# A change to a kernel

A Trainium2 kernel in raw Bass. Each change is traced through the code before it is run; then its result is given, and at the end why.

## The inputs

From the reference program:

~~~python
D_MODEL = 1024
BATCH = 1
SEQ = 256
DEPTH = 4
CTX_LEN = 256
GRID_W = 64
N_MIXERS = 3
WIDTH = D_MODEL
POOL_WINDOWS = (2, 4, 8, 16)
N_POOL_GROUPS = 4
POOL_GROUP = WIDTH // N_POOL_GROUPS
HEAD_DIM = 64
N_HEADS = WIDTH // HEAD_DIM
WIN_ROWS_MAX = 8
WIN_COLS = 16
CONV_WIDTH = 3
EPS = 1e-6
N_POOL_LAYERS = (DEPTH + 2) // 3
N_NA_LAYERS = (DEPTH + 1) // 3
N_CONV_LAYERS = DEPTH // 3
DEPTH_2 = 2
CHUNK = 64
D_HEAD = 64
QBLOCK = 128
ROPE_THETA = 10000.0
A_HEADS = 4
A_DV = 2 * D_HEAD
B_HEADS = 8
B_LOOKBACK = 8
B_BAND = (B_LOOKBACK + 1) * CHUNK
B_MAX_REL = 256
B_REL_SIZE = CHUNK + B_MAX_REL
C_HEADS = 4
C_DV = 2 * D_HEAD
N_BRANCH = 3
D_FF = 2816
A_QK = A_HEADS * 2 * D_HEAD
A_V = A_HEADS * A_DV
B_QKV = B_HEADS * D_HEAD
C_QK = C_HEADS * D_HEAD
C_V = C_HEADS * C_DV
SPLITS = (A_QK, A_QK, A_V, B_QKV, B_QKV, B_QKV, C_QK, C_QK, C_V, C_V, N_BRANCH * D_MODEL)
IN_COLS = sum(SPLITS)
_drawn_inputs = setup_inputs
def setup_inputs(seed=0):
    out = dict(first_inputs(seed))
    for name, value in second_inputs(seed + 1).items():
        if name != "x":
            out[name + "_2"] = value
    return out
def setup_inputs(seed=0):
    import zlib
    import numpy as np
    out = dict(_drawn_inputs(seed))
    spreads = {}
    factors = {'norm_g': 2.746,
     'na_rpb': 8.0,
     'conv_db': 8.0,
     'ffn1_norm_2': 3.905,
     'a_q_norm_2': 7.157,
     'a_k_norm_2': 6.998,
     'a_lambda_k1_2': 3.426,
     'a_subln_2': 13.165,
     'b_q_norm_2': 8.0,
     'b_k_norm_2': 8.0,
     'c_out_norm_2': 6.845,
     'ffn2_norm_2': 3.981,
     'b_rel_bias_2': 3.465}
    for name, (base, spread) in spreads.items():
        noise = np.random.default_rng([zlib.crc32(name.encode()), seed]).standard_normal(out[name].shape)
        drawn = base * np.exp(spread * noise) if base else spread * noise
        out[name] = __import__('jax').numpy.asarray(drawn.astype(out[name].dtype))
    for name, factor in factors.items():
        out[name] = (out[name] * factor).astype(out[name].dtype)
    return out
~~~

## The kernel

This version passes the check below. Parts that the changes do not touch are left out, as marked.

~~~python
from contextlib import ExitStack
import concourse.bass as bass
from concourse import mybir
F32 = mybir.dt.float32
F32R = mybir.dt.float32r
ALU = mybir.AluOpType
ACT = mybir.ActivationFunctionType
AX = mybir.AxisListType
P = 128
D = 1024
SEQ = 256
NT = SEQ // P
KC = D // P
EPS = 1e-6
DEPTH = 4
HD = 64
GRID_W = 64
NA_HEADS = 16
RPB_C = 31
RPB_HEAD = 15 * RPB_C
LAYERS = 2
FF = 2816
FF_PAIRS, FF_REST = 5, 256
# ... lines 24 to 30 left out
ADA_COLS = 6
ADA_FIRST = 4
ADA_PAIRED = 10
ADA_ORDER = (0, 2, 1, 3) + tuple(range(4, DEPTH * ADA_COLS))
ADA_AT = {"p0_in": {5: 4, 7: 5, 9: 6, 11: 7, 13: 8, 15: 9},
          "na_in": {5: 10, 7: 11, 9: 12, 11: 13, 13: 14, 15: 15, 17: 16, 19: 17},
          "cv_in": {5: 18, 9: 19, 13: 20, 26: 21}, "p3_in": {5: 22, 11: 23}}
ADA_SUMMED = (5, 7, 9) + tuple(range(10, DEPTH * ADA_COLS))
# ... lines 39 to 42 left out
C_COND, C_FFN1, C_MIX, C_FFN2, C_PSCALE, C_DW, C_DB, C_ADAB, C_NORMG = 0, 16, 32, 48, 64, 80, 104, 112, 208
NCOL = 240
AQ, AK, AV, BQ, BK, BV, CQ, CK, CV, CG, GATES = 0, 512, 1024, 1536, 2048, 2560, 3072, 3328, 3584, 4096, 4608
NA_COLS, NA_CTX, CTX_RES = 4096, 8192, 12288
POOL_COLS = 2048
# ... lines 48 to 50 left out
NA_ROW = 7680
# ... lines 52 to 64 left out
MIX_TURNS = ((AK, 4), (AK + 256, 6), (AQ, 0), (AQ + 256, 2), (BK, 12), (BK + 256, 14), (BQ, 8), (BQ + 256, 10), (CK, 18), (CQ, 16))
MIX_TURN_AT = {11: (0, 1), 13: (2, 3), 17: (4, 5), 19: (6, 7), 31: (8, 9)}
MIX_UNITS, MIX_SOFT, MIX_FIRST = 10, 8, 16
MIX_Y = {1: (41, 4, 8, 12), 0: (45, 6, 0, 4), 2: (49, 4, 16, 20)}
MERGED_BANK = (0, 1, 4, 5)
# ... lines 70 to 77 stand in the diff
G0, B0, GN = {}, {}, {}
_g = _b = 0
for _name, _ng, _nb in PLAN:
    G0[_name], B0[_name], GN[_name] = _g, _b, _ng
# ... lines 82 to 85 left out
def ada_of(stage, n):
    return {g - 4 * n: a for g, a in ADA_AT.get(stage, {}).items() if g // 4 == n}
# ... lines 88 to 90 left out
    def one(self, what):
        self.n += 1
        self.marks[self.name, what] = self.n
        return 1
    def count(self, what):
        return self.marks.get((self.name, what), 1)
def on(base, step, i):
    return base if i is None else i * step + base
def free(ap, dims, at=0):
    return bass.AP(ap.tensor, ap.offset + at, [list(ap.ap[0])] + [list(d) for d in dims])
def program(nc, I, out, marks):
    na_rows = nc.dram_tensor("na_rows", (GRID_W, NA_ROW), F32, kind="Internal").ap()
    rel_rows = nc.dram_tensor("rel_rows", (LAYERS, P, REL_PITCH), F32, kind="Internal").ap()
    with ExitStack() as ctx:
        def sb(name, shape, dt=F32):
            return ctx.enter_context(nc.sbuf_tensor(name, shape, dt))
        def sem(name):
            return ctx.enter_context(nc.semaphore(name))
# ... lines 109 to 121 stand in the diff
        na_mask = sb("na_mask", [P, SEQ])
        cols = sb("cols", [P, NCOL])
        mods = sb("mods", [P, DEPTH * 24, 2])
        gains = sb("gains", [P, DEPTH, 2, KC])
# ... lines 126 to 129 left out
        mix_cols = sb("mix_cols", [P, 8])
        lam = sb("lam", [P, 8])
        stat = sb("stat", [P, 64])
# ... lines 133 to 142 stand in the diff
        ada_in = [[sem(f"ada_in{u}{k}") for k in range(4)] for u in range(2)]
        ada_used, ada_turned, ada_read = sem("ada_used"), sem("ada_turned"), sem("ada_read")
# ... lines 145 to 147 left out
        group_used = sem("group_used")
        acc_free = [sem("acc_free0"), sem("acc_free1")]
        param_in, x_in, ctx_in, const_in = sem("param_in"), sem("x_in"), sem("ctx_in"), sem("const_in")
        bias_in = [sem("bias_in0"), sem("bias_in1")]
        scratch_in, rel_in = sem("scratch_in"), sem("rel_in")
        bias_masked = sem("bias_masked")
        table_in = sem("table_in")
# ... lines 155 to 157 left out
        pe_done, act_done, dve_done = sem("pe_done"), sem("act_done"), sem("dve_done")
        pe_s, act_s, dve_s, part_s = (Signal(x, n, marks) for x, n in ((pe_done, "pe"), (act_done, "act"), (dve_done, "dve"), (ada_part, "part")))
        def reads(b, i=None):
            return on(b // 2 + 2, 1, i)
# ... lines 162 to 169 left out
        def ada_sum(a, c, dims, at=0):
            return free(qt[:, 0:1, 0:1], dims, 16 * SEQ + 2 * P + (c if conditions(a) > 1 else a % 2) * 512 + at)
        def ada_bank(b, n, tiles):
            return bank_of_tile(b - 1, 3 - n if tiles > NT else 3)
        def bank_of_tile(b, t):
            return 2 * (b % 2) + t % 2 + 4 * (t // 2)
        def qk_lo_at(chunk):
            base, width = ((0, NA_COLS), (D, NA_COLS), (NA_CTX, 2048))[chunk // 8]
# ... lines 178 to 181 left out
        def qk_lo_pair(k):
            o, width = qk_lo_at(2 * k)
# ... lines 184 to 186 left out
        def na_rows_of(u, dims, at=0):
            where, o = ((full, 0), (full, 1024), (proj, CTX_RES))[u % 3]
# ... lines 189 to 202 left out
            return (1, 0, 1)[j // 4]
        def hidden_ready(engine, name, l, j):
# ... lines 205 to 211 stand in the diff
            else:
                engine.wait_ge(pe_done, pe_s.count(("sum", stage, t, nb)))
        def x_made(engine, stage, t, nb):
            if t == 1:
                engine.wait_ge(acc_free[(B0[stage] + nb) % 2], reads(B0[stage] + nb))
            else:
                engine.wait_ge(dve_done, dve_s.count(("x", stage, t, nb)))
# ... lines 219 to 226 left out
        def end_of(stage):
            return G0[stage] + GN[stage] - 1
        def pj(col, n, width, t=None, at=0, p0=0, p1=P):
            base = proj[p0:p1, 0:1]
            if t is None:
                return free(base, [[width, NT], [1, n]], at + col)
            return free(base, [[1, n]], at + t * width + col)
        block = ctx.enter_context(nc.Block())
        @block.sync
        def _(sp):
# ... lines 237 to 245 left out
            def ada_weights(a):
                v = I["ada_w"][ADA_ORDER[a] // ADA_COLS].rearrange("(c p) n -> p c n", p=P)
                for k in range(4):
                    before = a - 2 if a <= ADA_PAIRED else a - 1
# ... lines 250 to 408 left out
        def _(act):
            parts = [0]
            def split(n, i=None):
                for _ in range(n):
                    s = parts[0]
                    g = s
                    if g >= GROUPS:
                        return
                    act.wait_ge(raw_in[g % SLOTS], on(16 * (g // SLOTS + 1), 16, i))
                    act.activation(w_hi[:, g % SLOTS, :], raw[:, g % SLOTS, :],
                                   ACT.Copy).then_inc(hi_done, 1)
                    parts[0] += 1
            def load(dst, src, s):
                act.dma_start(dst, src).then_inc(s, 16)
# ... lines 423 to 434 left out
            def rms(key, t, src):
# ... lines 436 to 438 left out
                act.activation(rstat[:, t:t + 1], stat[:, t:t + 1], ACT.Sqrt, bias=eps[:],
                               scale=1.0 / D).then_inc(act_done, act_s.one(("rms", key, t)))
            def stream(t):
                return x_res[:, t, :] if t < NT else free(proj[:, 0:1], [[1, D]], CTX_RES + (t - NT) * D)
            def rms_halves(key, prev, t):
# ... lines 444 to 449 left out
                act.activation(rstat[:, t:t + 1], stat[:, 2 * t + 1:2 * t + 2], ACT.Sqrt, bias=stat[:, 8 + t:9 + t],
                               scale=1.0 / D).then_inc(act_done, act_s.one(("rms", key, t)))
# ... lines 452 to 506 left out
            def after_half(key, prev, k, gain):
# ... lines 508 to 510 left out
                rows_normed(key, 0)
                split(1)
# ... lines 513 to 525 stand in the diff
                    o = s * 1024 + nb * 512
# ... lines 527 to 533 stand in the diff
                        load(free(qt[:, 0:1, 0:1], [[1, D]]), bass.AP(I["final_g"].tensor, 0, [[0, P], [1, D]]), final_gain_in)
# ... lines 535 to 574 stand in the diff
                               ACT.Copy, scale=0.125 if k < 4 else 1.0).then_inc(act_done, act_s.one(("qk_hi", "na", k)))
            def na_z_high(k):
                act.wait_ge(dve_done, dve_s.count(("na_z", k)))
                act.wait_ge(group_used, end_of("na_in") + 1)
                act.activation(xt_hi[0][:, 2 * k:2 * k + 2, :], ps[:, NA_Z_BANK[k], :].rearrange("p (c n) -> p c n", c=2),
                               ACT.Copy).then_inc(act_done, act_s.one(("xhi", "naz", 0, k)))
            def na_gate(n):
                g = G0["na_in"] + 4 * n
                act.wait_ge(group_used, g + 4)
                act.activation(pj(3 * D + (n - 6) * 512, 512, NA_COLS), ps[:, 0:2, :], ACT.Tanh,
                               scale=0.5).then_inc(act_done, act_s.one(("na_tanh", n)))
# ... lines 586 to 708 left out
                def pair_of(n):
                    return ps[:, 2 * ((b + n) % 2):2 * ((b + n) % 2) + 2, :]
# ... lines 711 to 887 left out
        def _(pe):
            held, turned = {}, set()
            def read_out(bank):
                if bank in held:
                    reader, what = held.pop(bank)
                    pe.wait_ge(reader.sem, reader.count(what))
            def mm3(o, t, chunk, hi, lo, start, stop, s=None):
                s, at = t // 2 if s is None else s, slice((t % 2) * P, (t % 2 + 1) * P)
                h, c = xt_hi[s][:, chunk, at], xt_lo[s][:, chunk, at]
                pe.matmul(o, h, hi, start=start, stop=False)
                pe.matmul(o, h, lo, start=False, stop=False)
                return pe.matmul(o, c, hi, start=False, stop=stop)
            def bank_of(b, t):
                return 2 * (b % 2) + t % 2 + 4 * (t // 2)
            def weights(g, i=None):
                pe.wait_ge(lo_done, on(g + 1, 8, i))
                return g % SLOTS
            def ada_products(a, bank):
                for k in range(4):
                    pe.wait_ge(ada_in[ada_place(a)][k], ada_loads(a))
                    for c in range(2):
                        m = 2 * k + c
                        for j in range(4):
                            last = pe.matmul(ps[32 * j:32 * j + 32, bank, 0:P], cond[:, m, :],
                                             free(ada_slot(k, a), [[P, 4], [1, 32]], c * 512 + 32 * j), start=m == 0, stop=m == KC - 1)
                    last.then_inc(ada_used, 1)
            def ada_total(a, bank):
                n = conditions(a)
                pe.wait_ge(ada_used, 4 * a + 4)
                for j in range(4):
                    for c in range(n):
                        last = pe.matmul(ps[32 * j:32 * j + 32, bank, 0:P], pick[:, 1 - c:33 - c], ada_sum(a, c, [[P, 4], [1, 32]], 32 * j),
                                         start=c == 0, stop=c == n - 1)
                last.then_inc(ada_totalled, 1)
# ... lines 922 to 1034 left out
            def blocks(stage, n, nw, key, tiles=(0, 1)):
                g, b = G0[stage], B0[stage]
                ada = [ada_of(stage, j) for j in range(n)]
# ... lines 1038 to 1055 left out
            def last_chunks(stage, key, k0, k1, tiles, place, then, buf=None):
                g, b = G0[stage], B0[stage]
                turn_at = k0 + (1 if stage[0] in "fm" else 2)
                for t in tiles:
                    for nb in range(2):
                        for k in range(k0, k1):
# ... lines 1062 to 1066 left out
                                    x_made(pe, stage, 3, 1)
                                turn_tile(then, 0)
# ... lines 1069 to 1076 stand in the diff
                                last.then_inc(group_used, 1)
                        if t != tiles[-1] or nb == 0:
                            last.then_inc(pe_done, pe_s.one(("sum", stage, t, nb)))
            def turn(key, s, k, src, reader, first=0, bank=None):
                if bank is None:
                    bank = 4 + (k + first) % 4
                read_out(bank)
                for c in range(2):
                    for t in range(NT):
                        last = pe.transpose(ps[:, bank, c * SEQ + t * P:c * SEQ + (t + 1) * P], src(t, c), ident[:])
                last.then_inc(pe_done, pe_s.one(("tp", key, s, k)))
                held[bank] = reader
            def gates(key, l, s=0):
                for nb in range(2):
                    bank = gate_bank(key, s, nb)
                    read_out(bank)
                    for c in range(4):
                        col = mods[:, 24 * l + 16 + nb * 4 + c, s:s + 1]
                        last = pe.transpose(ps[:, bank, c * P:(c + 1) * P], free(col, [[0, P]]), ident[:])
                    last.then_inc(pe_done, pe_s.one(("gate", key, s, nb)))
# ... lines 1097 to 1115 stand in the diff
                                lo, hi = ((0, P + POOL_REACH), (P - POOL_REACH, SEQ))[t]
                                last = pe.matmul(ps[:, bank, c * SEQ + lo:c * SEQ + hi],
                                                 pj((2 * k + c) * P, P, POOL_COLS, t=t, at=s * 2 * POOL_COLS),
                                                 free(bias[:, 0:1], [[1, hi - lo]], k * 512 + t * SEQ + lo), start=t == 0, stop=t == 1,
# ... lines 1120 to 1158 stand in the diff
                                       w_lo[:, s, nb * 512:(nb + 1) * 512], k == 0, False)
                    if some[-1] == tiles[-1]:
# ... lines 1161 to 1172 stand in the diff
                    for k in range(4):
                        out_group(k, (2, 3))
                last_chunks(name + "_out", name + "z", 4, 8, (2, 3, 0, 1)[-2 * streams:], lambda k: k, "na" if streams > 1 else "f10")
# ... lines 1176 to 1396 left out
                        pe.wait_ge(reader.sem, reader.count(("qt", l, k)))
# ... lines 1398 to 1529 left out
        def _(dve):
# ... lines 1531 to 1537 left out
            dve.wait_ge(pe_done, pe_s.count("cols"))
            dve.tensor_copy(cols[:], ps[:, 4, 0:NCOL]).then_inc(dve_done, dve_s.one("cols"))
            dve.wait_ge(dve_done, dve_s.count("cols"))
            dve.wait_ge(act_done, act_s.count("cond"))
            def ada_block(a, bank):
                n, to = conditions(a), 4 * ADA_ORDER[a]
                if a in ADA_SUMMED:
                    dve.wait_ge(ada_totalled, ADA_SUMMED.index(a) + 1)
                else:
                    dve.wait_ge(ada_used, 4 * a + 4)
                if a > 1:
                    dve.wait_ge(ada_read, a - 1)
                dve.transpose(ps[:, bank, P:2 * P], ps[:, bank, 0:P]).then_inc(ada_turned, 1)
# ... lines 1551 to 1557 stand in the diff
                for c in range(n):
                    for m in range(KC):
                        k, half = m // 2, m % 2
                        w, scale = ada_slot(k, a)[:, half * 512:(half + 1) * 512], cond[:, m, c:c + 1]
                        if half == 0 and c == 0:
                            dve.wait_ge(ada_in[ada_place(a)][k], ada_loads(a))
                        if c + m:
                            before = (c, m - 1) if m else (c - 1, KC - 1)
                            if before[1] % 2 and before[0] == n - 1:
                                dve.wait_ge(ada_used, 4 * a + (before[1] + 1) // 2)
                            else:
                                dve.wait_ge(ada_part, part_s.count((a, *before)))
                        if m == 0:
                            last = dve.tensor_scalar(acc, w, scale, None, ALU.mult)
                        else:
                            to = acc if m < KC - 1 else ada_sum(a, c, [[1, 512]])
                            last = dve.scalar_tensor_tensor(out=to, in0=w, scalar=scale, in1=acc, op0=ALU.mult, op1=ALU.add)
                        if half and c == n - 1:
# ... lines 1576 to 1588 stand in the diff
            def ada_beside(stage, n, tiles):
                ada_sums(stage, n, tiles)
                ada_turns(stage, n, tiles)
# ... lines 1592 to 1596 left out
            def layer_gains(l):
                dve.wait_ge(ada_read, ADA_COLS * l + 4)
                for c in range(2 if l < 2 else 1):
                    dve.scalar_tensor_tensor(
                        out=gains[:, l, c, :], in0=mods[:, 24 * l + 8:24 * l + 16, c], scalar=1.0,
                        in1=cols[:, C_NORMG + 8 * l:C_NORMG + 8 * l + 8], op0=ALU.add, op1=ALU.mult).then_inc(dve_done, dve_s.one(("gains", l, c)))
                dve.wait_ge(dve_done, dve_s.count(("gains", l, 1 if l < 2 else 0)))
            def first_gains(half):
                dve.wait_ge(ada_read, 2 * half + 2)
# ... lines 1606 to 1625 left out
            def scaled_tile(key, t, scale, shift, half=None):
                n = KC // units_of(t)
                some = range(units_of(t)) if half is None else units_of_half(t, half)
# ... lines 1629 to 1637 left out
            def full_units(key, t, units, scale, shift):
                n = KC // units_of(t)
                for u in units:
                    dve.wait_ge(pe_done, pe_s.count(("tp", key, t, u)))
# ... lines 1642 to 1644 left out
                    last.then_inc(dve_done, dve_s.one(("full", key, t, u)))
            def low_of_tile(key, t, u, n):
                dve.wait_ge(act_done, act_s.count(("xhi", key, t, u)))
                at = (slice(None), slice(u * n, (u + 1) * n), slice((t % 2) * P, (t % 2 + 1) * P))
                dve.tensor_tensor(xt_lo[t // 2][at], ps[:, turn_bank(key, t, u), 0:n * P].rearrange("p (c n) -> p c n", c=n),
                                  xt_hi[t // 2][at].bitcast(F32), ALU.subtract).then_inc(dve_done, dve_s.one(("xt", key, t, u)))
            def low_of_normed(key, t, gain, unit=None):
                for u in range(4) if unit is None else (unit,):
                    dve.wait_ge(act_done, act_s.count(("xhi", key, t, u)))
                    for f in (2 * u, 2 * u + 1):
                        last = dve.scalar_tensor_tensor(
                            out=xt_lo[0][:, f, t * P:(t + 1) * P], in0=ps[:, turn_bank(key, t, u), (f % 2) * P:(f % 2 + 1) * P],
                            scalar=cols[:, gain + f:gain + f + 1], in1=xt_hi[0][:, f, t * P:(t + 1) * P].bitcast(F32),
                            op0=ALU.mult, op1=ALU.subtract)
# ... lines 1659 to 1669 stand in the diff
                                         scalar=scale, in1=qk_hi[:, 2 * k:2 * k + 2, :].bitcast(F32), op0=ALU.mult,
                                         op1=ALU.subtract).then_inc(dve_done, dve_s.one(("qk_lo", key, k)))
            def pair_of(b, s=0):
                k = 4 * s + 2 * (b % 2)
                return ps[:, k:k + 2, :]
            def bank_of(b, t):
                return 2 * (b % 2) + t % 2 + 4 * (t // 2)
# ... lines 1677 to 1721 left out
            def after_half(key, prev, factor, gain):
# ... lines 1723 to 1730 left out
                x_made(dve, prev, 1, 1)
                normed(key, 1)
# ... lines 1733 to 1766 stand in the diff
                    ada_beside("na_in", n, 4)
                    if n == 5:
                        for k in NA_EARLY:
                            low_of_qk("na", k, 0.125 if k < 4 else 1.0)
                    dve.wait_ge(group_used, g + 4 * n + 3 + 1)
# ... lines 1772 to 1775 left out
                def values(u):
                    dve.wait_ge(pe_done, pe_s.count(("na_out", u)))
                    dve.tensor_copy(pj((u // 4) * SEQ + (u % 2) * P, P, NA_COLS, t=(u // 2) % 2),
                                    ps[:, na_out_bank(u), 0:P]).then_inc(dve_done, dve_s.one(("na_o", u)))
                def turned(u):
                    dve.wait_ge(pe_done, pe_s.count(("na_t", u, 0)))
                    if u >= 2:
                        dve.wait_ge(pe_done, pe_s.count(("na_out", u - 2)))
# ... lines 1784 to 1812 left out
                def z_low(k):
                    dve.wait_ge(act_done, act_s.count(("xhi", "naz", 0, k)))
                    dve.tensor_tensor(xt_lo[0][:, 2 * k:2 * k + 2, :], ps[:, NA_Z_BANK[k], :].rearrange("p (c n) -> p c n", c=2),
                                      xt_hi[0][:, 2 * k:2 * k + 2, :].bitcast(F32), ALU.subtract)\
                       .then_inc(dve_done, dve_s.one(("xt", "naz", 0, k)))
# ... lines 1818 to 1861 left out
                def z_made(n):
                    dve.wait_ge(group_used, g + 4 * n + 3 + 1)
                    dve.wait_ge(acc_free[(b + n - 1) % 2], reads(b + n - 1))
                    dve.tensor_tensor(rows_of(n - 1), rows_of(n - 1), pair_of(b + n), ALU.mult).then_inc(acc_free[(b + n) % 2], 1)
# ... lines 1866 to 1895 left out
                    dve.tensor_tensor(v, v, free(proj[:, 0:1], [[1, 512]], CONV_Y + k * 512), ALU.mult)                       .then_inc(dve_done, dve_s.one(("full", "cvp", 0, k)))
# ... lines 1897 to 2311 left out
    first = np.clip(c[:P, None] - 8, 0, GRID_W - 16)
# ... lines 2313 to 2343 left out
~~~

## The check

Each version is built for the chip and then run in the instruction-level simulator with its race detector on. The run must end, and the outputs must be finite and agree with the reference within bounds. A version can fail by a data race, a semaphore race, a deadlock, NaN or inf, wrong values, a read of memory that it has not written, or a refusal by the build. The simulator fills memory that was never written with NaN and refuses most reads of bytes that still belong to an earlier tile.

## Change 1, to the kernel above

~~~diff
--- before.py
+++ after.py
@@ -70,8 +70,8 @@
 MIX_SCRATCH, MIX_DECAY = GATES, GATES + 2560
 MIX_STAT = (16, 0, 48, 32)
 Y_STAT = 48
-PLAN = [("p0_in", 16, 4), ("p0_grp", 2, 2), ("p0_out", 8, 2), ("na_in", 32, 8), ("na_out", 8, 2),
-        ("cv_in", 32, 8), ("cv_out", 8, 2), ("p3_in", 16, 4), ("p3_grp", 2, 2), ("p3_out", 8, 2)]
+PLAN = [("p0_in", 16, 4), ("p0_grp", 2, 0), ("p0_out", 8, 2), ("na_in", 32, 8), ("na_out", 8, 2),
+        ("cv_in", 32, 8), ("cv_out", 8, 2), ("p3_in", 16, 4), ("p3_grp", 2, 0), ("p3_out", 8, 2)]
 for _l in range(LAYERS):
     PLAN += [(f"f1_in{_l}", 44, 11), (f"f1_down{_l}", 22, 2), (f"mix_in{_l}", 60, 15), (f"branch{_l}", 12, 6),
              (f"mix_out{_l}", 8, 2), (f"f2_in{_l}", 44, 11), (f"f2_down{_l}", 22, 2)]
@@ -109,13 +109,11 @@
         raw = sb("raw", [P, SLOTS, SLOT])
         w_hi = sb("w_hi", [P, SLOTS, SLOT], F32R)
         w_lo = nc.alloc_sbuf_tensor_at("w_lo", [P, SLOTS, SLOT], F32R, offset=nc.lookup_mloc(raw).addr)
-        xt_hi = [sb("xt_hi", [P, KC, SEQ], F32R)]
-        xt_lo = [sb("xt_lo", [P, KC, SEQ], F32R)]
+        act_rows = sb("act_rows", [P, 2 * KC + 24, SEQ])
         full = sb("full", [P, 2048])
         x_res = sb("x_res", [P, NT, D])
         proj = sb("proj", [P, NT * IN_COLS])
         bias = sb("bias", [P, 3072])
-        qt = sb("qt", [P, 24, SEQ])
         pt = sb("pt", [P, 2048])
         ident = sb("ident", [P, P])
         diag_mask = sb("diag_mask", [P, 2 * P])
@@ -133,10 +131,9 @@
         rstat = sb("rstat", [P, 64])
         eps = sb("eps", [P, 1])
         warm = sb("warm", [P, 16])
-        where = nc.lookup_mloc(qt).addr
-        xt_hi.append(nc.alloc_sbuf_tensor_at("xt_hi_ctx", [P, KC, SEQ], F32R, offset=where))
-        xt_lo.append(nc.alloc_sbuf_tensor_at("xt_lo_ctx", [P, KC, SEQ], F32R, offset=where + KC * SEQ * 4))
-        qk_hi = nc.alloc_sbuf_tensor_at("qk_hi", [P, 24, SEQ], F32R, offset=where)
+        act_rows_r = nc.alloc_sbuf_tensor_at("act_rows_r", [P, 2 * KC + 24, SEQ], F32R, offset=nc.lookup_mloc(act_rows).addr)
+        xt_hi, xt_lo = ([act_rows_r[:, (2 * s + low) * KC:(2 * s + low + 1) * KC, :] for s in range(2)] for low in range(2))
+        qt, qk_hi = act_rows[:, 2 * KC:2 * KC + 24, :], act_rows_r[:, 2 * KC:2 * KC + 24, :]
         proj_r = nc.alloc_sbuf_tensor_at("proj_r", [P, NT * IN_COLS], F32R, offset=nc.lookup_mloc(proj).addr)
         ps = ctx.enter_context(nc.psum_tensor("ps", [P, 8, 512], F32))
         raw_in = [sem(f"raw_in{s}") for s in range(SLOTS)]
@@ -205,7 +202,22 @@
             b = B0[f"{name}_in{l}"] + (2 * (j // 2) + 1 if j < 2 * FF_PAIRS else 2 * FF_PAIRS)
             engine.wait_ge(acc_free[b % 2], reads(b))
         def gate_bank(key, s, nb):
-            return nb if key[0] == "p" and s == 0 else 4 + nb
+            return nb if key == "p3" else 4 + 2 * s + nb
+        def pooled_bank(streams, k, s):
+            return s if streams > 1 else (4, 6, 5, 7)[k]
+        def pool_features(f, streams):
+            return 4 + f % 4 if streams > 1 else pooled_bank(1, f // 2, 0)
+        def pool_gate(f, streams, n=512):
+            width = SEQ * streams
+            per = 1024 // width
+            return free(proj[:, 0:1], [[1, n]], f // per * POOL_COLS + D + f % per * width)
+        def both_streams(chunk, low=False):
+            return free(act_rows_r[:, KC * low + chunk, 0:1], [[2 * KC * SEQ, 2], [1, SEQ]])
+        def grouped(engine, name, f):
+            if f in (3, 7):
+                engine.wait_ge(group_used, G0[name + "_grp"] + f // 4 + 1)
+            else:
+                engine.wait_ge(pe_done, pe_s.count(("gp", name, f)))
         def sum_made(engine, stage, t, nb):
             if t == 1 and nb == 1:
                 engine.wait_ge(group_used, end_of(stage) + 1)
@@ -513,13 +525,6 @@
                 high_of_normed(key, 0, prev, gain)
                 rms_halves(key, prev, 1)
                 high_of_normed(key, 1, prev, gain)
-            def high_of_psum(key, s, n, slot0=0, last=None, first=0):
-                for k in range(n):
-                    act.wait_ge(pe_done, pe_s.count(("tp", key, s, k)))
-                    if last is not None:
-                        act.wait_ge(group_used, last + 1)
-                    act.activation(xt_hi[s][:, slot0 + 2 * k:slot0 + 2 * k + 2, :], ps[:, 4 + (k + first) % 4, :].rearrange(
-                        "p (c n) -> p c n", c=2), ACT.Copy).then_inc(act_done, act_s.one(("xhi", key, s, k)))
             def gate_rows(key, s=0):
                 for nb in range(2):
                     act.wait_ge(pe_done, pe_s.count(("gate", key, s, nb)))
@@ -527,7 +532,27 @@
                     act.activation(pt[:, o:o + 512], ps[:, gate_bank(key, s, nb), :], ACT.Copy).then_inc(act_done, act_s.one(("gate", key, s, nb)))
             def pool_layer(name, j, streams):
                 g, b = G0[name + "_in"], B0[name + "_in"]
-                for n in range(4):
+                def pooled_high(k):
+                    for s in range(streams):
+                        act.wait_ge(pe_done, pe_s.count(("tp", name + "d", s, k)))
+                        act.wait_ge(group_used, g + 12 + k + 1)
+                        act.activation(xt_hi[s][:, 2 * k:2 * k + 2, :], ps[:, pooled_bank(streams, k, s), :].rearrange("p (c n) -> p c n", c=2),
+                                       ACT.Copy).then_inc(act_done, act_s.one(("xhi", name + "d", s, k)))
+                def gate_silu(n, q):
+                    bk = 2 * ((b + n) % 2) + 4 * q
+                    return act.activation(pool_gate(4 * (n - 2) + 2 * q, streams, 1024), ps[:, bk:bk + 2, :], ACT.Silu)
+                def high_of_z(f):
+                    act.wait_ge(dve_done, dve_s.count(("full", name + "z", f if streams > 1 else f | 1)))
+                    grouped(act, name, f | 1)
+                    bank = pool_features(f, streams)
+                    scale = cols[:, C_PSCALE + 8 * j + f:C_PSCALE + 8 * j + f + 1]
+                    if streams > 1:
+                        act.activation(both_streams(f), ps[:, bank, :].rearrange("p (s n) -> p s n", s=2), ACT.Copy,
+                                       scale=scale).then_inc(act_done, act_s.one(("xhi", name + "z", f)))
+                    else:
+                        act.activation(xt_hi[0][:, f, :], ps[:, bank, f % 2 * SEQ:(f % 2 + 1) * SEQ], ACT.Copy,
+                                       scale=scale).then_inc(act_done, act_s.one(("xhi", name + "z", f)))
+                for n in range(3):
                     if streams == 1 and n == 0:
                         split(1)
                         load(free(bias[:, 0:1], [[1, 2048]]), I["bands"], table_in)
@@ -535,40 +560,42 @@
                         split(3)
                     else:
                         split(4 if n else 2)
-                    if n == 2 and streams > 1:
-                        load(na_rows[:, 0:NA_HEADS * RPB_HEAD], bass.AP(I["na_rpb"].tensor, 0, [[0, GRID_W], [1, NA_HEADS * RPB_HEAD]]),
-                             scratch_in)
-                    if n >= 2:
+                    if n == 2:
+                        if streams > 1:
+                            load(na_rows[:, 0:NA_HEADS * RPB_HEAD], bass.AP(I["na_rpb"].tensor, 0, [[0, GRID_W], [1, NA_HEADS * RPB_HEAD]]),
+                                 scratch_in)
                         act.wait_ge(group_used, g + 4 * n + 3 + 1)
-                        for s in range(streams):
-                            bk = 4 * s + 2 * ((b + n) % 2)
-                            ins = act.activation(pj(D + (n - 2) * 512, 512, POOL_COLS, at=s * 2 * POOL_COLS),
-                                                 ps[:, bk:bk + 2, :], ACT.Silu)
-                        ins.then_inc(acc_free[(b + n) % 2], 1)
-                for s in range(streams):
-                    high_of_psum(name + "d", s, 4, last=end_of(name + "_in"))
+                        for q in range(streams):
+                            last = gate_silu(2, q)
+                        last.then_inc(acc_free[b % 2], 1)
+                pooled_high(0)
                 split(2)
-                def high_of_z(s, k):
-                    act.wait_ge(pe_done, pe_s.count(("tp", name + "z", s, k)))
-                    act.wait_ge(group_used, end_of(name + "_grp") + 1)
-                    for c in range(2):
-                        f = 2 * k + c
-                        last = act.activation(xt_hi[s][:, f, :], ps[:, 4 + k, c * SEQ:(c + 1) * SEQ], ACT.Copy,
-                                              scale=cols[:, C_PSCALE + 8 * j + f:C_PSCALE + 8 * j + f + 1])
-                    last.then_inc(act_done, act_s.one(("xhi", name + "z", s, k)))
-                high_of_z(0, 0)
-                high_of_z(0, 1)
-                gate_rows(name, 0)
-                high_of_z(0, 2)
-                high_of_z(0, 3)
+                pooled_high(1)
+                split(2)
+                pooled_high(2)
                 if streams > 1:
+                    act.wait_ge(group_used, g + 16)
+                    gate_silu(3, 1).then_inc(act_done, act_s.one(("silu", name)))
+                    pooled_high(3)
+                    gate_silu(3, 0).then_inc(acc_free[(b + 1) % 2], 1)
+                    high_of_z(0)
                     split(1)
-                    for k in range(4):
-                        high_of_z(1, k)
+                    high_of_z(1)
+                    high_of_z(2)
+                    split(1)
+                    for f in range(3, 8):
+                        high_of_z(f)
+                    gate_rows(name, 0)
                     gate_rows(name, 1)
-                    split(3)
                 else:
-                    split(4)
+                    gate_rows(name, 0)
+                    act.wait_ge(group_used, g + 16)
+                    pooled_high(3)
+                    gate_silu(3, 0).then_inc(acc_free[(b + 1) % 2], 1)
+                    split(2)
+                    for f in range(8):
+                        high_of_z(f)
+                split(4)
             def na_high(k):
                 act.wait_ge(pe_done, pe_s.count(("tp", "naq", 0, k)))
                 act.activation(qk_hi[:, 2 * k:2 * k + 2, :], ps[:, NA_TURN_BANK[k], :].rearrange("p (c n) -> p c n", c=2),
@@ -1069,8 +1096,7 @@
                             if t == tiles[0] and nb == 0:
                                 pe.wait_ge(lo_done, g + k + 1)
                                 if k % 2 == 0:
-                                    for st in range(len(tiles) // 2):
-                                        pe.wait_ge(dve_done, dve_s.count(("xt", key, st, k // 2)))
+                                    pe.wait_ge(dve_done, dve_s.count(("xt", key, 0, k // 2)))
                             last = mm3(ps[:, bank_of(b + nb, t), :], t, place(k), w_hi[:, s, nb * 512:(nb + 1) * 512],
                                        w_lo[:, s, nb * 512:(nb + 1) * 512], False, k == k1 - 1, buf)
                             if t == tiles[-1] and nb == 1:
@@ -1097,19 +1123,46 @@
                     held[bank] = (act_s, ("gate", key, s, nb))
             def pool_layer(name, l, streams):
                 tiles = range(2 * streams)
-                blocks(name + "_in", 4, 512, name, tiles)
-                bi = B0[name + "_in"]
-                if l:
-                    pe.wait_ge(table_in, 16)
-                    pe.wait_ge(ada_read, DEPTH * ADA_COLS)
-                else:
-                    pe.wait_ge(const_in, 64)
-                    pe.wait_ge(ada_read, max(ADA_AT["p0_in"].values()) + 1)
-                for s in range(streams):
+                stage = name + "_in"
+                gi, bi = G0[stage], B0[stage]
+                blocks(stage, 2, 512, name, tiles)
+                def streams_product(o, weights_of, chunk, start, stop):
+                    high, low = (both_streams(chunk), both_streams(chunk, True)) if streams > 1 else (xt_hi[0][:, chunk, :], xt_lo[0][:, chunk, :])
+                    pe.matmul(o, weights_of(w_hi), high, start=start, stop=False, skip_group_check=True)
+                    pe.matmul(o, weights_of(w_lo), high, start=False, stop=False, skip_group_check=True)
+                    return pe.matmul(o, weights_of(w_hi), low, start=False, stop=stop, skip_group_check=True)
+                def feature_block(n, between={}):
+                    b, g, ada, before = bi + n, gi + 4 * n, ada_of(stage, n), max(ada_of(stage, n - 1).values(), default=None)
+                    pe.wait_ge(acc_free[b % 2], reads(b - 2))
                     for k in range(4):
-                        bank = 4 + k
-                        if streams > 1 and s == 0 and k in (0, 2):
-                            pe.wait_ge(acc_free[(bi + 2 + k // 2) % 2], reads(bi + 2 + k // 2))
+                        s = weights(g + k)
+                        if k in ada and ada[k] not in ADA_SUMMED:
+                            if streams > 1:
+                                pe.wait_ge(acc_free[(b - 1) % 2], reads(b - 1))
+                            if min(ada) < k:
+                                pe.wait_ge(ada_read, ada[k])
+                            ada_products(ada[k], bank_of(b - 1, 3))
+                        for j in range(4):
+                            if before is not None and (k, j) == ((0, 2) if streams > 1 else (1, 0)):
+                                pe.wait_ge(ada_read, before + 1)
+                            if streams > 1 and (k, j) == (3, 3):
+                                for i, a in enumerate(ada.values()):
+                                    if a in ADA_SUMMED:
+                                        ada_total(a, ada_bank(b, i, 4))
+                            o = ps[:, bank_of(b, j), :] if streams > 1 else ps[:, bank_of(b, j // 2), j % 2 * SEQ:(j % 2 + 1) * SEQ]
+                            for c in range(2):
+                                first = k == 0 and c == 0 and (streams > 1 or j % 2 == 0)
+                                last = streams_product(o, lambda w: w[:, s, c * 512 + j * P:c * 512 + (j + 1) * P], 2 * k + c, first, k == 3 and c == 1)
+                        last.then_inc(group_used, 1)
+                        if k in between:
+                            between[k]()
+                    if streams == 1:
+                        for i, a in enumerate(ada.values()):
+                            if a in ADA_SUMMED:
+                                ada_total(a, ada_bank(b, i, 2))
+                def pooled(k):
+                    for s in range(streams):
+                        bank = pooled_bank(streams, k, s)
                         read_out(bank)
                         for c in range(2):
                             for t in range(NT):
@@ -1120,39 +1173,56 @@
                                                  skip_group_check=True)
                         last.then_inc(pe_done, pe_s.one(("tp", name + "d", s, k)))
                         held[bank] = (dve_s, ("xt", name + "d", s, k))
-                g, b = G0[name + "_grp"], B0[name + "_grp"]
-                for h in range(2):
-                    s = weights(g + h)
-                    pe.wait_ge(acc_free[(bi + 2 + h) % 2], reads(bi + 2 + h))
-                    for t in tiles:
-                        if t % 2 == 0:
-                            pe.wait_ge(dve_done, dve_s.count(("xt", name + "d", t // 2, 2 * h + 1)))
-                        if t == NT and h == 0:
-                            for bank in range(4, 8):
-                                read_out(bank)
-                        for pg in range(2):
-                            for c in range(2):
-                                w = slice(pg * 512 + c * 256, pg * 512 + c * 256 + 256)
-                                last = mm3(ps[:, bank_of(b + h, t), pg * 256:pg * 256 + 256], t, 2 * (2 * h + pg) + c,
-                                           w_hi[:, s, w], w_lo[:, s, w], c == 0, c == 1)
-                    last.then_inc(group_used, 1)
-                def turn_z(s, k):
-                    turn(name + "z", s, k, lambda t, c: pj((2 * k + c) * P, P, POOL_COLS, t=t, at=s * 2 * POOL_COLS),
-                         (dve_s, ("xt", name + "z", s, k)))
-                pe.wait_ge(acc_free[b % 2], reads(b))
-                turn_z(0, 0)
-                turn_z(0, 1)
-                gates(name, l)
-                pe.wait_ge(acc_free[(b + 1) % 2], reads(b + 1))
-                turn_z(0, 2)
-                turn_z(0, 3)
+                def first_pooled():
+                    pe.wait_ge(acc_free[bi % 2], reads(bi + 2))
+                    if streams > 1:
+                        pe.wait_ge(const_in, 64)
+                    else:
+                        pe.wait_ge(table_in, 16)
+                        pe.wait_ge(ada_read, DEPTH * ADA_COLS)
+                    pooled(0)
+                def third_pooled():
+                    pooled(2)
+                    if streams == 1:
+                        gates(name, l)
+                feature_block(2)
+                feature_block(3, {0: first_pooled, 1: lambda: pooled(1), 2: third_pooled, 3: lambda: pooled(3)})
+                g = G0[name + "_grp"]
+                for f in range(8):
+                    k = f // 2
+                    if f % 4 == 0:
+                        s = weights(g + f // 4)
+                    if f % 2 == 0:
+                        for st in range(streams):
+                            pe.wait_ge(dve_done, dve_s.count(("xt", name + "d", st, k)))
+                    bank = pool_features(f, streams)
+                    if streams > 1:
+                        if f == 0:
+                            pe.wait_ge(ada_read, max(ADA_AT["p0_in"].values()) + 1)
+                        if f == 2:
+                            pe.wait_ge(act_done, act_s.count(("silu", name)))
+                        read_out(bank)
+                        o = ps[:, bank, :]
+                    else:
+                        if f % 2 == 0:
+                            read_out(bank)
+                        o = ps[:, bank, f % 2 * SEQ:(f % 2 + 1) * SEQ]
+                    for c in range(2):
+                        at = k % 2 * 512 + c * SEQ + f % 2 * P
+                        last = streams_product(o, lambda w: w[:, s, at:at + P], 2 * k + c, c == 0, c == 1)
+                    if f in (3, 7):
+                        last.then_inc(group_used, 1)
+                    else:
+                        last.then_inc(pe_done, pe_s.one(("gp", name, f)))
+                    held[bank] = (dve_s, ("xt", name + "z", 0, k) if f % 2 else ("xte", name, f))
                 go, bo = G0[name + "_out"], B0[name + "_out"]
-                read_out(0)
-                read_out(1)
+                pe.wait_ge(acc_free[(bi + 1) % 2], reads(bi + 3))
+                for bank in range(4):
+                    read_out(bank)
                 def out_group(k, some):
                     s = weights(go + k) if some[0] == 0 else (go + k) % SLOTS
-                    if k % 2 == 0:
-                        pe.wait_ge(dve_done, dve_s.count(("xt", name + "z", some[0] // 2, k // 2)))
+                    if some[0] == 0:
+                        pe.wait_ge(dve_done, dve_s.count(("xt", name + "z", 0, k // 2) if k % 2 else ("xte", name, k)))
                     for t in some:
                         for nb in range(2):
                             last = mm3(ps[:, bank_of(bo + nb, t), :], t, k, w_hi[:, s, nb * 512:(nb + 1) * 512],
@@ -1161,12 +1231,8 @@
                         last.then_inc(group_used, 1)
                 for k in range(4):
                     out_group(k, (0, 1))
-                    if streams > 1:
-                        if k < 2:
-                            turn_z(1, 2 * k)
-                            turn_z(1, 2 * k + 1)
-                        if k == 2:
-                            gates(name, l, 1)
+                    if streams > 1 and k in (1, 2):
+                        gates(name, l, k - 1)
                 if streams > 1:
                     for bank in range(4, 8):
                         read_out(bank)
@@ -1551,7 +1617,7 @@
                 dve.wait_ge(ada_turned, a + 1)
                 dve.tensor_tensor(mods[:, to:to + 4, 0:n], free(ps[:, bank, 0:1], [[32, 4], [1, n]], P),
                                   free(cols[:, 0:1], [[1, 4], [0, n]], C_ADAB + to), ALU.add).then_inc(ada_read, 1)
-            def ada_summed(a, bank):
+            def ada_summed(a, bank, between=None):
                 acc, n = ps[:, bank, :], conditions(a)
                 dve.wait_ge(ada_read, a - 1)
                 dve.wait_ge(ada_used, 4 * a)
@@ -1576,13 +1642,15 @@
                             last.then_inc(ada_used, 1)
                         else:
                             last.then_inc(ada_part, part_s.one((a, c, m)))
-            def ada_sums(stage, n, tiles):
+                    if c == 0 and between is not None:
+                        between()
+            def ada_sums(stage, n, tiles, between=None):
                 b, some = B0[stage] + n, list(ada_of(stage, n).values())
                 if some:
                     dve.wait_ge(acc_free[(b - 1) % 2], reads(b - 1))
                 for i, a in enumerate(some):
                     if a in ADA_SUMMED:
-                        ada_summed(a, ada_bank(b, i, tiles))
+                        ada_summed(a, ada_bank(b, i, tiles), between)
             def ada_turns(stage, n, tiles):
                 for i, a in enumerate(ada_of(stage, n).values()):
                     ada_block(a, ada_bank(B0[stage] + n, i, tiles))
@@ -1659,11 +1727,6 @@
                     last.then_inc(dve_done, dve_s.one(("xt", key, t, u)))
             def modulated(l):
                 return (lambda s, f: gains[:, l, s, f:f + 1]), (lambda s, f: mods[:, 24 * l + f, s:s + 1])
-            def low_of_psum(key, s, n, slot0=0, first=0):
-                for k in range(n):
-                    dve.wait_ge(act_done, act_s.count(("xhi", key, s, k)))
-                    dve.tensor_tensor(xt_lo[s][:, slot0 + 2 * k:slot0 + 2 * k + 2, :], ps[:, 4 + (k + first) % 4, :].rearrange(
-                        "p (c n) -> p c n", c=2), xt_hi[s][:, slot0 + 2 * k:slot0 + 2 * k + 2, :].bitcast(F32), ALU.subtract).then_inc(dve_done, dve_s.one(("xt", key, s, k)))
             def low_of_qk(key, k, scale):
                 dve.wait_ge(act_done, act_s.count(("qk_hi", key, k)))
                 dve.scalar_tensor_tensor(out=qk_lo_pair(k), in0=ps[:, NA_TURN_BANK[k], :].rearrange("p (c n) -> p c n", c=2),
@@ -1733,34 +1796,56 @@
                 low_of_normed(key, 1, gain)
             def pool_layer(name, l, j, streams):
                 g, b = G0[name + "_in"], B0[name + "_in"]
-                for n in range(4):
+                def pooled_low(k):
+                    for s in range(streams):
+                        dve.wait_ge(act_done, act_s.count(("xhi", name + "d", s, k)))
+                        dve.tensor_tensor(xt_lo[s][:, 2 * k:2 * k + 2, :], ps[:, pooled_bank(streams, k, s), :].rearrange("p (c n) -> p c n", c=2),
+                                          xt_hi[s][:, 2 * k:2 * k + 2, :].bitcast(F32), ALU.subtract).then_inc(dve_done, dve_s.one(("xt", name + "d", s, k)))
+                def z_made(f):
+                    grouped(dve, name, f)
+                    dve.wait_ge(acc_free[(b + f // 4) % 2], reads(b + 2 + f // 4))
+                    bank = pool_features(f, streams)
+                    v = ps[:, bank, :]
+                    dve.tensor_tensor(v, v, pool_gate(f if streams > 1 else f - 1, streams), ALU.mult).then_inc(dve_done, dve_s.one(("full", name + "z", f)))
+                def z_low(f):
+                    dve.wait_ge(act_done, act_s.count(("xhi", name + "z", f)))
+                    bank = pool_features(f, streams)
+                    scale = cols[:, C_PSCALE + 8 * j + f:C_PSCALE + 8 * j + f + 1]
+                    if streams > 1:
+                        last = dve.scalar_tensor_tensor(out=both_streams(f, True), in0=ps[:, bank, :].rearrange("p (s n) -> p s n", s=2), scalar=scale,
+                                                        in1=both_streams(f).bitcast(F32), op0=ALU.mult, op1=ALU.subtract)
+                    else:
+                        last = dve.scalar_tensor_tensor(out=xt_lo[0][:, f, :], in0=ps[:, bank, f % 2 * SEQ:(f % 2 + 1) * SEQ], scalar=scale,
+                                                        in1=xt_hi[0][:, f, :].bitcast(F32), op0=ALU.mult, op1=ALU.subtract)
+                    last.then_inc(dve_done, dve_s.one(("xt", name + "z", 0, f // 2) if f % 2 else ("xte", name, f)))
+                for n in range(3):
                     ada_beside(name + "_in", n, 2 * streams)
                     if n < 2:
                         dve.wait_ge(group_used, g + 4 * n + 3 + 1)
                         for s in range(streams):
                             last = dve.tensor_copy(pj(n * 512, 512, POOL_COLS, at=s * 2 * POOL_COLS), pair_of(b + n, s))
                         last.then_inc(acc_free[(b + n) % 2], 1)
-                for s in range(streams):
-                    low_of_psum(name + "d", s, 4)
-                g2, b2 = G0[name + "_grp"], B0[name + "_grp"]
-                for h in range(2):
-                    dve.wait_ge(group_used, g2 + h + 1)
-                    dve.wait_ge(acc_free[(b + 2 + h) % 2], reads(b + 2 + h))
-                    for s in range(streams):
-                        at = s * 2 * POOL_COLS
-                        last = dve.tensor_tensor(pj(h * 512, 512, POOL_COLS, at=at), pair_of(b2 + h, s),
-                                                 pj(D + h * 512, 512, POOL_COLS, at=at), ALU.mult)
-                    last.then_inc(acc_free[(b2 + h) % 2], 1)
-                for s in range(streams):
-                    for k in range(4):
-                        dve.wait_ge(act_done, act_s.count(("xhi", name + "z", s, k)))
-                        for c in range(2):
-                            f = 2 * k + c
-                            last = dve.scalar_tensor_tensor(
-                                out=xt_lo[s][:, f, :], in0=ps[:, 4 + k, c * SEQ:(c + 1) * SEQ],
-                                scalar=cols[:, C_PSCALE + 8 * j + f:C_PSCALE + 8 * j + f + 1], in1=xt_hi[s][:, f, :].bitcast(F32),
-                                op0=ALU.mult, op1=ALU.subtract)
-                        last.then_inc(dve_done, dve_s.one(("xt", name + "z", s, k)))
+                pooled_low(0)
+                ada_sums(name + "_in", 3, 2 * streams, lambda: pooled_low(1))
+                if streams == 1:
+                    pooled_low(1)
+                pooled_low(2)
+                ada_turns(name + "_in", 3, 2 * streams)
+                pooled_low(3)
+                if streams > 1:
+                    for f in range(8):
+                        z_made(f)
+                        if f:
+                            z_low(f - 1)
+                    z_low(7)
+                else:
+                    z_made(1)
+                    for f in (3, 5, 7):
+                        z_made(f)
+                        z_low(f - 3)
+                        z_low(f - 2)
+                    z_low(6)
+                    z_low(7)
             def na_layer():
                 g, b = G0["na_in"], B0["na_in"]
                 for n in range(6):
~~~

### Trace

1. Hunks in order.
- PLAN: `p0_grp`, `p3_grp` take 0 blocks instead of 2; every later B0 drops by 2 or 4.
- SBUF: `xt_hi`, `xt_lo`, `qt`, `qk_hi` become views of `act_rows` and `act_rows_r`.
- Helpers: `gate_bank`, `pooled_bank`, `pool_features`, `pool_gate`, `both_streams`, `grouped`.
- ACT: `high_of_psum` removed; `pool_layer` rewritten; new marks `silu` and per-feature `xhi`.
- PE: `last_chunks` waits on stream 0 only; gate blocks 2, 3 and group products become feature-major; `out_group` waits change.
- DVE: `between` hook in `ada_summed`; `low_of_psum` removed; `pooled_low`, `z_made`, `z_low` added.

2. Counts. `reads(b) = b//2 + 2` counts one `acc_free` increment per block of each parity. The removed DVE loop gave one increment per parity per grp stage, and PLAN removes the same two blocks; parity is kept. `group_used` for grp still rises twice, at f = 3 and 7. With `G0["p0_in"]` = 0, `G0["p0_grp"]` = 16, `grouped` awaits 17 and 18. These agree.

3. Layout. `act_rows` has 40 rows: hi0 0-7, lo0 8-15, hi1 16-23, lo1 24-31; `qt` is rows 16-39, aliasing stream 1 as before. Bytes: 40 KiB against 8+8+24. `both_streams` starts at row `8*low+chunk`, step 4096 elements = 16 rows, giving a 512-column float32r moving operand into one bank. `pool_gate` for p0: f=0 at 1024, f=1 at 1536, f=2 at 3072, f=7 at 7680; these avoid the value copies at 0-1023, 2048-3071, 4096-5119, 6144-7167. `gate_silu(2,0)` writes 1024-2047 from banks 0-1 (j = 0, 1), `(2,1)` features 2-3 from banks 4-5: consistent with `bank_of(b,j)` = 0,1,4,5.

4. PE order in p0 (bi = 0). Block 2 uses banks 0,1,4,5, block 3 banks 2,3,6,7. `ada_of` gives block 2 {1:6, 3:7}, block 3 {1:8, 3:9}; 7 and 9 are summed. Block 2: a=6 goes to `bank_of(1,3)` = 7 after `acc_free[1]` ≥ 2; a=7 uses `ada_bank(2,1,4)` = 6. Block 3 awaits `ada_read` ≥ 8 at (0,2), before its first write to bank 6. Block 3: a=8 in bank 5 after `acc_free[0]` ≥ 3, a=9 in bank 4. Pooled results use banks 0 and 1, behind `first_pooled` and `read_out`. No shared bank is left open here.

5. Can the p0 interleave stall? Unseen `ada_summed` lines are few; `conditions` is left out. DVE: `pooled_low(0)`, then `ada_summed(9)` awaits `ada_used` ≥ 36 (PE at k=1), then `pooled_low(1)` needs `xhi d 1`, needing `group_used` ≥ 14 (after k=1). PE `pooled(2)` needs `xt d 1`: given. `ada_total(9)` at (3,3) needs `ada_used` ≥ 40, from DVE after `between`: given. `pooled(3)` needs `xt d 2`, issued before `ada_turns`. ACT `split` calls: 2+4+4 reach group 9 plus the earlier lead; the lead is in lines left out, and the totals per layer are old 14+2+4 = 20, new 10+4+2+4 = 20 for p0; for p3, old 4·4+2+4 = 22, new 12+4+2+4 = 22.

6. Overwrite of `xt_hi` chunks by `pooled_high(k)`. Chunks 2k, 2k+1 are last read by block 3's k-group, and ACT awaits `group_used` ≥ 13+k. The Trainium skill, "PSUM — Partial Sum Buffer", states that matmuls complete in program order, so the increment covers earlier readers. `pooled_low` follows through `xhi`.

7. p0 group products, banks 4,5,6,7,4,5,6,7. f=0: bank 4 held a=9, closed by `ada_read` ≥ 10, which also covers a=8 in bank 5. f=2: bank 6 is read by `gate_silu(3,1)` (banks 6-7), closed by the `silu` wait. f=4: `read_out(4)` awaits `xte 0`. `z_made(0)` awaits `gp 0` and `acc_free[0]` ≥ 3; `z_made(4)` awaits `acc_free[1]` ≥ 3, raised by `gate_silu(3,0)`, while features 6-7 come from the earlier `gate_silu(3,1)`, whose `silu` mark precedes `xhi d 3`, awaited by `pooled_low(3)`. All four gate regions are written before being read.

8. z overwriting d. `high_of_z(f)` writes chunk f of both streams; PE reads d chunks 2k, 2k+1 for f = 2k and 2k+1. `grouped(act, name, f | 1)` covers it: f=0 awaits `gp 1`, f=2 `group_used` ≥ 17, f=4 `gp 5`, f=6 ≥ 18. Does `gp 5` need ACT progress past f=4? It needs `read_out(5)`, `xt z 0 0`, from f=1 only. `z_low(f)` follows `xhi`. No cycle arises.

9. Out stage, p0. `out_group` k=0 awaits `xte 0`, k=1 `xt z 0 0`, k=2 `xte 2`, k=3 `xt z 0 1`; each mark covers both streams. `last_chunks` at k=4 awaits `("xt","p0z",0,2)`, set by `z_low(5)`, at k=6 index 3: both exist. Banks 0-1 are freed by `read_out`, banks 2-3 by `acc_free[1]` ≥ `reads(3)`.

10. Gates in p0. `gate_bank` gives 4,5 for s=0 and 6,7 for s=1. `gates` calls `read_out(bank)`: held entries are `xte 4`, `xt z 0 2`, `xte 6`, `xt z 0 3`. ACT copies after `gate` marks; PE then `read_out(4..7)` awaits those copies before tiles 2-3. DVE finished its reads before the PE write, so ACT reads alone.

11. p3 (streams = 1). B0: 0,4,4,6,14,16,24,26; bi = 26. Block 28 banks 0-1, block 29 banks 2-3. `first` is set for j even only; j odd finds cleared bits and overwrites disjoint columns, which the same skill page lists as a working idiom. Ada: a=22 in block 1, a=23 in block 2, `ada_bank(28,0,2)` = `bank_of_tile(27,3)` = 7; `first_pooled` awaits `ada_read` ≥ 24 before banks 4,6,5,7 are written. `gates` writes banks 0-1 after `first_pooled` awaited `reads(28)`. ACT `gate_rows` precedes `pooled_high(3)`; PE needs nothing from it until the out-stage `read_out`.

12. p3 group products. f=0,1 use bank 4, f=2,3 bank 6, then 5, 7. `start` at c==0 for odd f clears bits of a finished group only; data stays. `read_out` at even f awaits `xt d k`. DVE `z_made(1)` awaits `gp 1`, so both halves are complete; `pool_gate(0,1)` spans features 0-1, 512 wide. ACT awaits `full 1` for f=0,1. Bank 4: ACT `high_of_z(1)` reads columns 256-511 while DVE `z_low(0)` may read columns 0-255, as `z_low(0)` awaits only `xhi z 0`. The old code signalled after both halves. The same skill page says two engines on one bank × quadrant collide, read against read and disjoint columns included. Nothing orders these two: `z_low(0)` follows `z_made(3)` on DVE, which ACT's f=1 does not precede by any semaphore. The same recurs for f = 2/3, 4/5, 6/7.

13. Weighing. p0 closes at every place traced, since each feature has its own bank. The open fault is the unordered ACT read and DVE read of one PSUM bank in p3, most exposed at f=6/7 where `z_low(6)` starts as ACT begins f=7. It depends on overlap on the chip but is unordered on every schedule. No printed count, stall or build fault comes earlier. A PSUM bank conflict is forecast, with the reservation that both accesses are reads of disjoint bytes.

Verdict before the run: it fails with a data race (chance of passing: 42 in 100).

### Result

The version failed with a data race.

~~~text
PsumBankConflict: PSUM bank conflict (core 0): DVE READ(ps) and the earlier Activation READ(ps) both use PSUM bank 4, partitions 0-31, and nothing orders them: the earlier instruction is Activation instruction #378 and engine DVE is only synchronized with Activation instructions through #377.
Prior Instruction I-2848 : ACT Activation wait:S[pe_done]>=168 out=[dt.float32r@act_rows_r_50_set+256:[[10240, 128], [1, 256]]] in=[dt.float32@ps_set+2304:[[4096, 128], [1, 256]], 0, dt.float32@cols_set+73:[[240, 128], [1, 1]], 0] func=ActivationFunctionType.Copy  update:S[act_done]++1
Current Instruction I-14945 : DVE TensorScalarPtr wait:S[act_done]>=204 out=[dt.float32r@act_rows_r_50_set+2048:[[10240, 128], [1, 256]]] in=[dt.float32@ps_set+2048:[[4096, 128], [1, 256]], dt.float32@cols_set+72:[[240, 128], [1, 1]], dt.float32@act_rows_r_50_set:[[10240, 128], [1, 256]]] op0=AluOpType.mult reverse0=False op1=AluOpType.subtract reverse1=False apply_transpose=False is_tensor_scalar_addr=False is_scalar_tensor_tensor=True is_tensor_tensor_scan=False negate_second_output=False  update:S[dve_done]++1
~~~

## Trying a fix

Step 12 found it. Scale columns 73 and 72 are `C_PSCALE + 8 * j + f` with j = 1: `high_of_z(1)` reads bank 4 beside `z_low(0)`, whose `act_done` 204 covers only f = 0. With one stream, `z_low` must await the mark of `f | 1`, for all four pairs.

~~~diff
--- before.py
+++ after.py
@@ -1809,5 +1809,5 @@
                     dve.tensor_tensor(v, v, pool_gate(f if streams > 1 else f - 1, streams), ALU.mult).then_inc(dve_done, dve_s.one(("full", name + "z", f)))
                 def z_low(f):
-                    dve.wait_ge(act_done, act_s.count(("xhi", name + "z", f)))
+                    dve.wait_ge(act_done, act_s.count(("xhi", name + "z", f if streams > 1 else f | 1)))
                     bank = pool_features(f, streams)
                     scale = cols[:, C_PSCALE + 8 * j + f:C_PSCALE + 8 * j + f + 1]
~~~

Each even `z_low` now starts after both ACT reads of its bank. No cycle arises: `high_of_z(f)` and `high_of_z(f | 1)` need only `full` of the odd feature and PE's group products, and `z_made(f | 1)` precedes both `z_low` calls. The two-stream path keeps its waits, and no count changes. The reservation is a fault after this point in p3 or in the left-out stages, whose B0 moved, that the first stop hid. Chance of passing: 82 in 100.

The patched version passed the check.

The pass bears out the cause, and with it the forecast that no stall follows. The patch cures the fault: the even `z_low` now follows both ACT reads, though the patched version was not run on a chip. It gives up DVE's work on the even half beside ACT's on the odd half. In the two-stream path a bank holds one feature at a time (f and f + 4 take turns behind `read_out`), so no other printed place needs the change.

## Why change 1 failed

The rule is in the message and in the Trainium skill, "PSUM — Partial Sum Buffer": two engines on one bank and quadrant collide, even read against read on disjoint columns. Before the change, `high_of_z(s, k)` signalled once, after both halves of the bank. By that page a chip raises `PSUM_COLLISION` and can return wrong data when the reads overlap.

The trace in hindsight. The forecast was right, and step 12 decided it, by the right pair of calls and the right rule.

The result settles step 13's reservation: reads of disjoint bytes in one bank count as a conflict. Step 13 thought f = 6/7 most exposed; the checker stopped at f = 0/1, and the one repaired line covers all four pairs. Step 13's reason for p0, that each feature has its own bank, is false as worded: by step 7's list features f and f + 4 share a bank, and `read_out` orders them.

Step 5 rested in part on left-out lines (the `split` lead, `conditions`); the patched version's pass in the simulator supports its no-stall finding. Its `ada_used` values 36 and 40 follow from printed waits, `4 * a` in `ada_summed` and `4 * a + 4` in `ada_total` with a = 9. Its remark that a few lines of `ada_summed` are unseen is loose, since the listing and the diff together print all of it.

To carry over. When a change splits one completion signal into per-half signals for results that share a PSUM bank, check that every two accesses by different engines to that bank in the same 32 partitions are ordered, one way or the other, and not only those to the same columns.
